# A change to a kernel

A Trainium2 kernel in raw Bass. Each change is traced through the code before it is run; then its result is given, and at the end why.

## The inputs

From the reference program:

~~~python
D_MODEL = 1024
BATCH = 1
SEQ = 256
DEPTH = 2
CTX_LEN = 256
GRID_W = 64
W_A = D_MODEL // 4
A_GROUPS = 4
A_CHUNK = 128
W_B = D_MODEL // 4
CONV_W = 3
HEAD_DIM = 64
W_C = D_MODEL // 2
N_HEADS = W_C // HEAD_DIM
N_KV = 2
WINDOW = 128
BLOCK = 128
MIX_WIDTH = W_A + W_B + W_C
ROPE_BASE = 10000.0
QUARTER = HEAD_DIM // 4
ATTN_SCALE = HEAD_DIM ** -0.5
EPS = 1e-6
SPLITS = (W_A, 2 * W_A, 2 * W_A + W_B, 2 * W_A + 2 * W_B, 2 * W_A + 3 * W_B,
          2 * W_A + 3 * W_B + W_C, 2 * W_A + 3 * W_B + W_C + N_KV * HEAD_DIM)
KV_START = 2 * W_A + 3 * W_B + W_C
IN_COLS = KV_START + 2 * N_KV * HEAD_DIM
N_EXPERTS = 16
N_GROUPS = 4
EXPERTS_PER_GROUP = N_EXPERTS // N_GROUPS
TOP_K = 2
D_EXPERT = 512
kernel_name = "hybrid_parallel_mixer_diffusion_trunk"
_drawn_inputs = setup_inputs
def setup_inputs(seed: int = 0) -> dict:
    key = jax.random.key(seed)
    ks = jax.random.split(key, 24)
    f32 = jnp.float32
    def nrm(k, shape, s):
        return jax.random.normal(k, shape, f32) * s
    return {
        "x": nrm(ks[0], (BATCH, SEQ, D_MODEL), 1.0),
        "c": nrm(ks[1], (BATCH, D_MODEL), 1.0),
        "ctx": nrm(ks[2], (BATCH, CTX_LEN, D_MODEL), 1.0),
        "c_ctx": nrm(ks[3], (D_MODEL,), 1.0),
        "w_mod": nrm(ks[4], (DEPTH, D_MODEL, 6 * D_MODEL), 0.5 * D_MODEL ** -0.5),
        "b_mod": nrm(ks[5], (DEPTH, 6 * D_MODEL), 0.02),
        "norm1_g": 1.0 + nrm(ks[6], (DEPTH, D_MODEL), 0.02),
        "norm2_g": 1.0 + nrm(ks[7], (DEPTH, D_MODEL), 0.02),
        "w_in": nrm(ks[8], (DEPTH, D_MODEL, IN_COLS), D_MODEL ** -0.5),
        "gmlp_g": 1.0 + nrm(ks[9], (DEPTH, W_A), 0.02),
        "w_s": nrm(ks[10], (DEPTH, A_GROUPS, A_CHUNK, A_CHUNK), A_CHUNK ** -0.5),
        "b_s": nrm(ks[11], (DEPTH, A_GROUPS, A_CHUNK), 0.02),
        "conv_w": nrm(ks[12], (DEPTH, CONV_W, W_B), CONV_W ** -0.5),
        "attn_sink": nrm(ks[13], (DEPTH, N_HEADS), 0.5),
        "w_out": nrm(ks[14], (DEPTH, MIX_WIDTH, D_MODEL), MIX_WIDTH ** -0.5),
        "router_w": nrm(ks[15], (D_MODEL, N_EXPERTS), D_MODEL ** -0.5),
        "router_b": nrm(ks[16], (N_EXPERTS,), 0.01),
        "w_gate": nrm(ks[17], (DEPTH, N_EXPERTS, D_MODEL, D_EXPERT), D_MODEL ** -0.5),
        "w_up": nrm(ks[18], (DEPTH, N_EXPERTS, D_MODEL, D_EXPERT), D_MODEL ** -0.5),
        "w_down": nrm(ks[19], (DEPTH, N_EXPERTS, D_EXPERT, D_MODEL), D_EXPERT ** -0.5),
        "final_g": 1.0 + nrm(ks[20], (D_MODEL,), 0.02),
    }
def setup_inputs(seed=0):
    import zlib
    import numpy as np
    out = dict(_drawn_inputs(seed))
    spreads = {}
    factors = {'gmlp_g': 6.049, 'b_s': 8.0, 'attn_sink': 21.756, 'final_g': 8.779}
    for name, (base, spread) in spreads.items():
        noise = np.random.default_rng([zlib.crc32(name.encode()), seed]).standard_normal(out[name].shape)
        drawn = base * np.exp(spread * noise) if base else spread * noise
        out[name] = __import__('jax').numpy.asarray(drawn.astype(out[name].dtype))
    for name, factor in factors.items():
        out[name] = (out[name] * factor).astype(out[name].dtype)
    return out
~~~

## The kernel

This version passes the check below. Parts that the changes do not touch are left out, as marked.

~~~python
from contextlib import ExitStack
import numpy as np
import concourse.bass as bass
from concourse import mybir
F32 = mybir.dt.float32
I32 = mybir.dt.int32
U32 = mybir.dt.uint32
ALU = mybir.AluOpType
ACT = mybir.ActivationFunctionType
AX = mybir.AxisListType.X
P = 128
MB = 1 << 20
# ... lines 13 to 15 left out
SLOTS = 32
RING = 3
MASKED = -1e30
C_ID, C_COS, C_SIN, C_MASK, C_FOLD, C_COUNT = 0, 128, 256, 384, 640, 656
C_PLACE = 788
N_CONST = 789
# ... lines 22 to 35 left out
    ], axis=1).astype(np.float32)
# ... lines 37 to 39 left out
    before = (np.arange(n_experts)[None, :] < np.arange(n_experts + 1)[:, None]).reshape(1, -1)
    return np.concatenate([i < j, np.ones((P, P)), np.tile(before, (P, 1))], axis=1).astype(np.float32)
class Stage:
    def __init__(self, sem, total):
        self.sem, self.total = sem, total
    def at(self, layer, n):
        return layer * self.total + n
# ... lines 47 to 57 left out
        self.eng, self.sem, self.n = eng, sem, 0
# ... lines 59 to 62 left out
    def link(self, ins):
        self.eng.wait_ge(self.sem, self.inc(ins))
def hybrid_trunk(nc, x, c, ctx, c_ctx, w_mod, b_mod, norm1_g, norm2_g, w_in, gmlp_g, w_s, b_s,
                 conv_w, attn_sink, w_out, router_w, router_b, w_gate, w_up, w_down, final_g,
                 consts, rconsts, out):
    DEPTH, D, _ = w_mod.shape
    KD = D // P
    W_A = gmlp_g.shape[1]
    A_GROUPS = w_s.shape[1]
# ... lines 72 to 74 left out
    W_C = NH * HD
# ... lines 76 to 81 left out
    SCALE = HD ** -0.5
    NE = w_gate.shape[1]
    FE = w_gate.shape[3]
    KF = FE // P
    NX, NALL = 2, 4
    MODW = 6 * D
    NTILE = 2 * NALL * P // SLOTS + 2 * NE + 4
    AHEAD = P // SLOTS
    Q = D // AHEAD
    NP = 6 * DEPTH
# ... lines 92 to 97 stand in the diff
    es = ExitStack()
    with es:
        def sb(name, shape, dt=F32):
            return es.enter_context(nc.sbuf_tensor(name, shape, dt))
        def sem(name):
            return es.enter_context(nc.semaphore(name))
        def lsem(name):
            return [sem(f"{name}_{l}") for l in range(DEPTH)]
        mod_d = nc.dram_tensor("mod_rows", [DEPTH, 2, MODW], F32).ap()
        hsort = nc.dram_tensor("h_by_expert", [NTILE * SLOTS, D], F32).ap()
        ysort = nc.dram_tensor("y_by_expert", [NTILE * SLOTS, D], F32).ap()
        SLOT = 2 * KD * FE + KF * D
        big = sb("weight_ring", [P, RING * SLOT])
        xres = sb("residual", [P, NALL, D])
        ybuf = sb("conv_y", [P, D])
        vbuf = sb("gmlp_v", [P, D])
        qkbuf = sb("qk_tokens", [P, NALL * (W_C + 256) + NALL * P])
        qtbuf = sb("q_k_transposed", [P, 4096])
        cst = sb("consts_sb", [P, N_CONST])
        mrow = sb("modulation_sums", [P, MH])
        esum = sb("sink_minus_max", [P, NH])
        wst = sb("w_s_transposed", [P, A_GROUPS, P])
        bsb = sb("b_s_rows", [P, 2, P])
        rwb = sb("router_w_sb", [P, KD, NE])
        mt = sb("layer_columns", [P, 32])
# ... lines 123 to 132 left out
        rsum = sb("prob_sum", [P, 2, NH])
        esink = sb("sink_prob", [P, NH])
        rden = sb("inverse_sum", [P, NH])
# ... lines 136 to 141 stand in the diff
        def gate_half(l, e, n, hf):
            if l + 1 == DEPTH and isinstance(e, int) and e == 2:
                apart = xres[:, NX:NALL, :].rearrange("p t n -> p (t n)") if hf == 0 else qtbuf[:, 2048:4096]
# ... lines 145 to 173 left out
        def hr(l, i):
            return work(l, 10240 + 1024 * i, 1024)
        def prob(l, i):
            return work(l, 10240 + 1024 * i, 1024).rearrange("p (r n) -> p r n", r=2)
        def wmodbuf(m):
# ... lines 179 to 188 stand in the diff
        def logit_quarters(l):
            return work(l, 9744, P)
# ... lines 191 to 195 left out
        rows = qtbuf[:, 0:P]
        ws_raw = qtbuf[:, P:P + 512].rearrange("p (h q) -> p h q", h=A_GROUPS)
# ... lines 198 to 207 left out
        ysb = [qkbuf[:, (8 + i) * Q:(9 + i) * Q] for i in range(2)]
# ... lines 209 to 217 left out
        ones = qkbuf[:, 832:960]
# ... lines 219 to 222 left out
        place = mt[:, 30:31]
        def final_x(t):
            return sums[:, :].rearrange("p (j t n) -> p t j n", j=AHEAD, t=NX)[:, t]
        def quarters_of(ap):
            return ap.rearrange("p (j n) -> p j n", j=AHEAD)
        def pick_bank(T):
            return pb[(6, 7, 2, 3)[T]]
# ... lines 230 to 236 stand in the diff
        pb = [es.enter_context(nc.psum_tensor(f"bank{i}", [P, 512], F32)) for i in range(2)]
        sums = es.enter_context(nc.psum_tensor("bank2to5", [P, 2048], F32))
        pb += [sums[:, i * 512:(i + 1) * 512] for i in range(4)]
        pb += [es.enter_context(nc.psum_tensor(f"bank{i}", [P, 512], F32)) for i in (6, 7)]
# ... lines 241 to 255 left out
        s_rowsp = Stage(sem('s_rows_turned'), 2)
        s_cols = Stage(sem('s_columns_w_s_sink'), 3)
# ... lines 258 to 304 left out
        s_route = Stage(sem('s_mask_tiles_weights'), 3)
        s_slot = Stage(sem("s_slot_numbers"), 1)
        s_tot = Stage(sem("s_tile_total"), 1)
        s_zeros = sem('s_zeros')
        s_hz = sem('s_hsort_zero')
        s_scat = Stage(sem("s_scatter"), 128)
# ... lines 311 to 317 left out
        s_hT = lsem('s_hT')
        s_gu = lsem('s_gateup')
# ... lines 320 to 322 left out
        s_d = lsem('s_down')
        s_y = lsem('s_y')
# ... lines 325 to 332 stand in the diff
        s_g2q = sem('s_g2_quarters')
        s_g2 = Stage(sem("s_g2"), 32)
        s_yg = [Stage(sem(f"s_ygather_{t}"), 32) for t in range(NALL)]
        s_yl = Stage(sem("s_ylow_scaled"), 4)
        s_comb = Stage(sem("s_combined"), 4)
# ... lines 338 to 343 left out
        s_yz = sem("s_ysort_rest")
        s_pl = sem("s_pool_chain")
        s_passed, s_pool_passed = sem("s_passed"), sem("s_pool_passed")
# ... lines 347 to 385 left out
        N_ROWS = MT_GMLP + 2
# ... lines 387 to 550 left out
        def _(pool):
# ... lines 552 to 568 left out
            for l in range(DEPTH):
# ... lines 570 to 585 left out
                if l == 0:
# ... lines 587 to 592 left out
                    for n in range(2 * NE * SLOTS // P, NZ):
                        pool.dma_start(ysort[n * P:(n + 1) * P, :], zeros).then_inc(s_yz, 16)
# ... lines 595 to 597 left out
                if l == 0:
                    pool.wait_ge(s_hz, 16 * NZ)
                    pool.wait_ge(s_yz, 16 * (NZ - 2 * NE * SLOTS // P))
                if l + 1 == DEPTH:
                    nc.gpsimd.memset(ones, 1.0)
                    nc.gpsimd.memset(spread, 0.0).then_inc(s_sp, 1)
                    nc.gpsimd.memset(ysb[0], 0.0).then_inc(s_y[l], 1)
                    continue
                pool.wait_ge(s_slot.sem, s_slot.at(l, 1))
                for t in range(NT[l]):
                    for k in range(2):
                        pool.indirect_dma_start(
                            out=hsort, out_offset=bass.IndirectOffsetOnAxis(ap=posi[:, k, t:t + 1].bitcast(U32), axis=0),
                            in_=h2[:, t, :], in_offset=None).then_inc(s_scat.sem, 16)
                pool.wait_ge(s_scat.sem, s_scat.at(l, 32 * NT[l]))
                pool.wait_ge(s_first.sem, s_first.at(l, s_first.total))
                load_rows(pool, l + 1)
                load_small(pool, l + 1)
                pool.wait_ge(s_tot.sem, s_tot.at(l, 1))
                pairs = pool.value_load(tab[l][0:1, NE + 1:NE + 2], min_val=NE - 2, max_val=NTILE // 2 - 4)
                with pool.Fori(0, pairs) as n:
                    for i in range(2):
                        pool.wait_ge(s_hT[l], n * 2 + (3 + i))
# ... lines 621 to 634 stand in the diff
        @block.scalar
        def _(act):
            def copy_mod(piece):
# ... lines 638 to 641 left out
                    act.wait_ge(s_modw[piece % 2], 32 * n_stored(piece, piece % 2))
                a = 64 * (piece % 2)
# ... lines 644 to 650 stand in the diff
                    for k in range(HK):
                        ins = nc.scalar.activation(ht(l)[:, k, t * P:(t + 1) * P], bank[:, k * P:(k + 1) * P], ACT.Identity,
                                                   scale=a1t[:, s, k:k + 1], bias=sht[:, s, k:k + 1])
                ins.then_inc(s_tA.sem, 1)
            def copy_turned(piece):
                act.wait_ge(s_modt, n_turned(piece + 1))
                for s in range(2):
                    ins = nc.scalar.copy(modt[:, piece // 6, piece % 6, s, :].rearrange("p (h b) -> p h b", h=2),
                                         mod_bank(piece)[:, :].rearrange("p (b q h r) -> p q h b r", b=4, q=2, h=2)[:, piece % 2, :, :, s])
# ... lines 660 to 666 stand in the diff
            for l in range(DEPTH):
                for t in range(NALL):
                    if l > 0:
                        act.wait_ge(s_comb.sem, s_comb.at(l - 1, t + 1))
# ... lines 671 to 674 left out
                    nc.scalar.activation(hr(l, t % 2), xres[:, t, :], ACT.Square, accum_out=st[:, 0, t:t + 1]).then_inc(s_ss.sem, 1)
                    if l > 0 and t == 0:
                        scale_low(l - 1, 2)
                        act.wait_ge(s_cols.sem, s_cols.at(l, 1))
# ... lines 679 to 696 left out
                for n, (kind, i, eng) in enumerate(proj_jobs(l)):
# ... lines 698 to 709 left out
                    N = NT[l] * P
# ... lines 711 to 776 left out
                def columns2(t):
# ... lines 778 to 780 left out
                    nc.scalar.copy(hr(l, t % 2)[:, 0:512], pb[4 + 2 * (t % 2)][:, :]).then_inc(s_h2A.sem, 1)
                for t in range(NT[l]):
                    act.wait_ge(s_ox.sem, s_ox.at(l, NT[l] + t + 1))
                    nc.scalar.activation(h2[:, t, :], xres[:, t, :], ACT.Square, accum_out=st[:, 2, t:t + 1]).then_inc(s_ss2.sem, 1)
# ... lines 785 to 795 left out
                def silu(T):
                    act.wait_ge(s_gu[l], T + 1)
# ... lines 798 to 805 stand in the diff
                        silu(T)
# ... lines 807 to 834 stand in the diff
                nc.scalar.activation(quarters_of(hr(l, t)), final_x(t), ACT.Square, accum_out=st[:, 0, t:t + 1]).then_inc(s_ssf, 1)
        @block.tensor
        def _(pe):
            pe.wait_ge(s_const, 16)
            pe.wait_ge(s_cvec, 32)
            pe.transpose(pb[0][:, 0:16], work(0, 9216, 128)[0:16, :], ident[0:16, 0:16]).then_inc(s_ctp, 1)
# ... lines 841 to 853 left out
            def turn_mod(piece):
                pe.wait_ge(s_mr, piece + 1)
                R = 64 + 64 * (piece % 2)
                for b in range(MH // P):
                    mm = pe.transpose(mod_bank(piece)[:, b * P:b * P + R], mrow[0:R, b * P:(b + 1) * P], ident[0:R, 0:R])
                mm.then_inc(s_modt, 1)
            for l in range(DEPTH):
# ... lines 861 to 871 stand in the diff
                    for hf in range(2):
                        if t >= 2:
                            copied = s_tA if hf == 0 else s_tV
# ... lines 875 to 881 stand in the diff
                        pe.wait_ge(s_hmA, t // NX + 1)
# ... lines 883 to 900 left out
                for n, (kind, i, _) in enumerate(J):
# ... lines 902 to 908 stand in the diff
                    elif kind == "c" and i == 0:
# ... lines 910 to 917 left out
                            pe.wait_ge(s_pV.sem, s_pV.at(l, evacuated(J, n - 3, "V")))
                    N = cols_of[kind][1]
# ... lines 920 to 980 left out
                        pe.wait_ge(s_ptV.sem, s_ptV.at(l, pt_done(l, i, "V")))
# ... lines 982 to 1002 left out
                pe.wait_ge(s_pV.sem, s_pV.at(l, evacuated(J, len(J), "V")))
# ... lines 1004 to 1129 left out
                def add_to_sums(T, last):
                    pe.wait_ge(s_sp, T + 2)
                    pe.wait_ge(s_y[l], T + 2)
                    for t in range(NX):
                        for j in range(AHEAD):
                            mm = pe.matmul(pb[2 + j][:, t * Q:(t + 1) * Q], spread[32 * j:32 * j + 32, t * P:(t + 1) * P], ysb[0][32 * j:32 * j + 32, :],
# ... lines 1136 to 1145 stand in the diff
                    pe.wait_ge(s_route.sem, s_route.at(l, 2))
                    hi = first_tile_index(1)
# ... lines 1148 to 1151 left out
                    lo = 0
                    for e in range(NE):
# ... lines 1154 to 1158 left out
                        lo = hi
                        if e + 2 <= NE:
                            hi = first_tile_index(e + 2)
                    add_to_sums(hi - 1, True)
                    continue
                pe.wait_ge(s_route.sem, s_route.at(l, 2))
                hi = first_tile_index(1)
# ... lines 1166 to 1172 left out
                pick_first(0)
                pick_first(1)
# ... lines 1175 to 1180 stand in the diff
                    gate_up(lo, l + e, e // RING + 1, True)
                    if e == NE - 1:
                        pe.wait_ge(s_tot.sem, s_tot.at(l, 1))
# ... lines 1184 to 1190 stand in the diff
            link = dv.link
            V = nc.vector
            def rows1(l, t):
                dve.wait_ge(s_r1.sem, s_r1.at(l, t + 1))
                if t >= 2:
                    dve.wait_ge(s_ta.sem, s_ta.at(l, 2 * (t - 1)))
                V.tensor_scalar(hr(l, t % 2), xres[:, t, :], st[:, 1, t:t + 1], None, ALU.mult).then_inc(s_hr.sem, 1)
            def add_mod(piece):
                dve.wait_ge(s_mh, piece + 1)
                a = 64 * (piece % 2)
# ... lines 1201 to 1207 stand in the diff
                link(V.tensor_tensor(sht[:, :, :], modt[:, l, 0, :, :], both(MT_BIAS), ALU.add))
                V.scalar_tensor_tensor(out=a1t[:, :, :], in0=a1s[:, :, :], scalar=1.0, in1=both(MT_N1),
                                       op0=ALU.add, op1=ALU.mult).then_inc(s_cols.sem, 1)
# ... lines 1211 to 1221 stand in the diff
                    for k in range(HK):
                        kk = HK + k
# ... lines 1224 to 1239 stand in the diff
                N = NT[l] * P
                if l == 0:
# ... lines 1242 to 1250 left out
                    for s in range(2):
                        for kk in range(HK, KD):
                            h = ht(l)[:, kk, s * NX * P:(s + 1) * NX * P]
                            ins = V.tensor_scalar(h, h, a1t[:, s, kk:kk + 1], sht[:, s, kk:kk + 1], ALU.mult, ALU.add)
                        ins.then_inc(s_hmV, 1)
# ... lines 1256 to 1486 left out
                V.tensor_copy(tab[l][0:1, 0:NE + 1], start_[0:1, :]).then_inc(s_route.sem, 1)
# ... lines 1488 to 1494 left out
                def one_hot():
                    link(V.tensor_tensor(equal, cst[:, C_COUNT + 1:C_COUNT + 1 + SLOTS].unsqueeze(1).unsqueeze(1).broadcast_to([P, 2, NX, SLOTS]),
                                         posf[:, :, 0:NX].unsqueeze(3).broadcast_to([P, 2, NX, SLOTS]), ALU.is_equal))
                    return V.tensor_tensor(onehot, equal[:, 0], equal[:, 1], ALU.add)
# ... lines 1499 to 1505 stand in the diff
                    def choose(a, b):
                        e4 = slots_equal[:, :, :, 0:b - a]
                        link(V.tensor_tensor(e4, counts[:, a:b].unsqueeze(1).unsqueeze(1).broadcast_to([P, 2, T_, b - a]),
                                             posf[:, :, 0:T_].unsqueeze(3).broadcast_to([P, 2, T_, b - a]), ALU.is_equal))
                        V.tensor_tensor(picked[:, :, a:b], e4[:, 0], e4[:, 1], ALU.add).then_inc(s_pick.sem, 1)
                    choose(0, SLOTS)
# ... lines 1512 to 1523 stand in the diff
                V.tensor_reduce(wtk[:, 0, 0:T_], t3(gate), AX, ALU.add).then_inc(s_route.sem, 1)
                def first_rows(T):
                    dve.wait_ge(s_first.sem, s_first.at(l, T + 1))
                    V.transpose(hTe.rearrange("p (b s) -> p b s", b=KD), in_blocks(pick_bank(T)[:, 0:Q], KD)).then_inc(s_hT[l], 1)
                def turn_rows(i, loaded):
                    dve.wait_ge(s_hrow[i], loaded * 64)
                    V.transpose(hTe.rearrange("p (b s) -> p b s", b=KD), in_blocks(hrow[i], KD)).then_inc(s_hT[l], 1)
                def product(T):
                    dve.wait_ge(s_si[l], T + 1)
                    if l + 1 == DEPTH:
                        dve.wait_ge(s_sp, T + 1)
                    elif not isinstance(T, int) or T > 0:
                        dve.wait_ge(s_aT[l], T)
                    V.tensor_tensor(ae, sg, gate_bank(l)[2 * SLOTS:P, 0:Q], ALU.mult).then_inc(s_a[l], 1)
                    dve.wait_ge(s_a[l], T + 1)
                def turn_a():
                    for c in range(2):
                        ins = V.transpose(aTe[c * 2 * SLOTS:(c + 1) * 2 * SLOTS, :].rearrange("p (k s) -> p k s", k=KF),
                                          in_blocks(ae[:, c * P:(c + 1) * P], KF))
                    ins.then_inc(s_aT[l], 1)
                def turn_picked(T):
                    dve.wait_ge(s_pk, T + 1)
                    V.transpose(hTe.rearrange("p (b s) -> p b s", b=KD), in_blocks(pb[6][:, 0:Q], KD)).then_inc(s_hT[l], 1)
                def chain(ins, value):
                    ins.then_inc(s_ch, 1)
                    dve.wait_ge(s_ch, value)
                def next_one_hot(n):
                    chain(V.tensor_scalar(posf[:, :, 0:NX], posf[:, :, 0:NX], -float(SLOTS), None, ALU.add), n + 1)
                    chain(V.tensor_tensor(equal, cst[:, C_COUNT + 1:C_COUNT + 1 + SLOTS].unsqueeze(1).unsqueeze(1).broadcast_to([P, 2, NX, SLOTS]),
                                          posf[:, :, 0:NX].unsqueeze(3).broadcast_to([P, 2, NX, SLOTS]), ALU.is_equal), n + 2)
                    V.tensor_tensor(onehot, equal[:, 0], equal[:, 1], ALU.add).then_inc(s_oh, 1)
# ... lines 1555 to 1567 stand in the diff
                        turn_a()
                        turn_picked(T + 1)
                        next_one_hot(T * 4 + 2)
                        for k in range(2):
                            ins = V.scalar_tensor_tensor(out=hits[:, k], in0=place_rows[:, k], scalar=place, in1=gate_rows[:, k],
# ... lines 1573 to 1575 left out
                        V.tensor_tensor(spread, hits[:, 0], hits[:, 1], ALU.add).then_inc(s_sp, 1)
                        chain(V.tensor_scalar(place, place, float(SLOTS), None, ALU.add), T * 4 + 6)
# ... lines 1578 to 1584 stand in the diff
                    product(T)
                    if T > 0:
                        dve.wait_ge(s_d[l], T)
# ... lines 1588 to 1615 stand in the diff
                dve.wait_ge(s_ssf, NX)
                dve.wait_ge(s_rf, t + 1)
# ... lines 1618 to 1642 left out
~~~

## The check

Each version is built for the chip and then run in the instruction-level simulator with its race detector on. The run must end, and the outputs must be finite and agree with the reference within bounds. A version can fail by a data race, a semaphore race, a deadlock, NaN or inf, wrong values, a read of memory that it has not written, or a refusal by the build. The simulator fills memory that was never written with NaN and refuses most reads of bytes that still belong to an earlier tile.

## Change 1, to the kernel above

~~~diff
--- before.py
+++ after.py
@@ -92,6 +92,7 @@
     HK = KD // 2
     MH = D // 2
     FIRST = 4
+    TAIL = 4
     NZ = NTILE * SLOTS // P
     NT = [NALL if l < DEPTH - 1 else NX for l in range(DEPTH)]
     LEAST = [2 if n == NALL else 1 for n in NT]
@@ -136,6 +137,8 @@
         posf = sb("slot_numbers_f", [P, 2, NALL])
         posi = sb("slot_numbers", [P, 2, NALL], I32)
         wtk = sb("gate_weights", [P, 2, NALL])
+        stored_i = sb("stored_slot_numbers", [P, 2, NX], I32)
+        stored_w = sb("stored_gate_weights", [P, 2, NX])
         tab = [mrow[0:1, 32 * l:32 * l + 32].bitcast(I32) for l in range(DEPTH)]
         def slot(n, a=0, m=SLOT):
             return big[:, (n % RING) * SLOT + a:(n % RING) * SLOT + a + m]
@@ -179,10 +182,18 @@
             a = {2: 2 * SLOT + 4096, 3: KD * win_at["b"]}.get(m, KD * IN_COLS + (m % 2) * HK * D)
             return big[:, a:a + HK * D].rearrange("p (k n) -> p k n", k=HK)
         def ybuf2(t, k):
-            if t == NALL - 1:
-                return qkbuf[:, 1536 + 1024 * k:2560 + 1024 * k]
-            a = 4096 + 1024 * (2 * t + k)
+            a = SLOT + 6144 + 1024 * (2 * t + k) if t < NX else 4096 + 1024 * (2 * (t - NX) + k)
             return big[:, a:a + 1024]
+        tail_diag = [qkbuf[:, 2560 + 512 * i:3072 + 512 * i] for i in range(2)]
+        tail_places = qkbuf[:, 0:512].rearrange("p (k t) -> p k t", k=2)
+        tail_gates = qkbuf[:, 2560:3072].rearrange("p (k t) -> p k t", k=2)
+        tail_hits = qtbuf[:, 3072:3584].rearrange("p (k t) -> p k t", k=2)
+        def tail_spread(c):
+            return qtbuf[:, 2048 + 256 * c:2304 + 256 * c]
+        def result(T, c=None):
+            if c in (0, 1):
+                return qtbuf[:, 3584 + Q * c:3584 + Q * (c + 1)]
+            return ysb[T % 2]
         rt0 = 8192
         def chosen_experts(l):
             return work(l, rt0 + 896, (NALL + 1) * NE)
@@ -230,7 +241,13 @@
         def gate_bank(l):
             return pb[0 if l + 1 < DEPTH else 1]
         def down_bank(l):
-            return pb[4 if l + 1 < DEPTH else 0]
+            return pb[1 if l + 1 < DEPTH else 0]
+        def rows_bank(l):
+            return pb[2 if l == 0 else 0]
+        def w_s_bank(l):
+            return pb[3 if l == 0 else 1]
+        def h1_bank(l, t, hf):
+            return pb[4 + (2 * t + hf + (0 if l == 0 else 2)) % 4]
         def in_blocks(ap, n):
             return ap.rearrange("p (i b) -> p b i", b=n)
         ident = cst[:, C_ID:C_ID + P]
@@ -325,8 +342,9 @@
         s_yd = [sem(f's_ystored_{i}') for i in range(2)]
         s_oh = sem('s_tile_onehot')
         s_pk = sem('s_tile_rows_picked')
-        s_diag = sem('s_diagonals')
-        s_bc, s_bcA = sem('s_token_rows'), sem('s_token_rows_copied')
+        s_diag = Stage(sem('s_diagonals'), 2)
+        s_bc, s_bcA = Stage(sem('s_token_rows'), 2), Stage(sem('s_token_rows_copied'), 2)
+        s_tsp, s_tsum = sem('s_tail_spread'), sem('s_tail_summed')
         s_sp = sem('s_spread_matrix')
         s_sum = sem('s_tile_summed')
         s_ch = sem('s_dve_tile_chain')
@@ -621,14 +639,21 @@
                         for q in range(AHEAD):
                             pool.dma_start(hrow[i][q * SLOTS:(q + 1) * SLOTS, :],
                                            hsort[bass.ds((n * 2 + (AHEAD + i)) * SLOTS, SLOTS), q * Q:(q + 1) * Q]).then_inc(s_hrow[i], 16)
+                def gather(t, numbers):
+                    for k in range(2):
+                        pool.indirect_dma_start(
+                            out=ybuf2(t, k), out_offset=None, in_=ysort,
+                            in_offset=bass.IndirectOffsetOnAxis(ap=numbers[:, k, t:t + 1].bitcast(U32), axis=0)).then_inc(s_yg[t].sem, 16)
+                for i in range(2):
+                    pool.wait_ge(s_yd[i], pairs * 64)
+                pool.sem_inc(s_pool_passed, 1)
+                for t in range(NX):
+                    gather(t, stored_i)
                 for i in range(2):
                     pool.wait_ge(s_yd[i], pairs * 64 + 128)
                 pool.sem_inc(s_pool_passed, 1)
-                for t in range(NT[l]):
-                    for k in range(2):
-                        pool.indirect_dma_start(
-                            out=ybuf2(t, k), out_offset=None, in_=ysort,
-                            in_offset=bass.IndirectOffsetOnAxis(ap=posi[:, k, t:t + 1].bitcast(U32), axis=0)).then_inc(s_yg[t].sem, 16)
+                for t in range(NX, NT[l]):
+                    gather(t, posi)
             for t in range(NX):
                 pool.wait_ge(s_ssf, t + 1)
                 inv_root(st[:, 1, t:t + 1], st[:, 0, t:t + 1], D).then_inc(s_rf, 1)
@@ -644,7 +669,7 @@
                 nc.scalar.copy(mrow[a:a + 64, :], mod_bank(piece)[64 - a:128 - a, :]).then_inc(s_mh, 1)
             def columns1(l, t):
                 act.wait_ge(s_ta.sem, s_ta.at(l, 2 * t + 1))
-                bank, s = pb[4 + (2 * t) % 4], t // NX
+                bank, s = h1_bank(l, t, 0), t // NX
                 if l == 0:
                     ins = nc.scalar.copy(ht(l)[:, 0:HK, t * P:(t + 1) * P], bank[:, :].rearrange("p (k t) -> p k t", k=HK))
                 else:
@@ -660,7 +685,7 @@
                 ins.then_inc(s_modtc, 1)
             def scale_low(l, t):
                 act.wait_ge(s_yg[t].sem, s_yg[t].at(l, 32))
-                nc.scalar.activation(ybuf2(t, 0), ybuf2(t, 0), ACT.Copy, scale=wtk[:, 0, t:t + 1]).then_inc(s_yl.sem, 1)
+                nc.scalar.activation(ybuf2(t, 0), ybuf2(t, 0), ACT.Copy, scale=(stored_w if t < NX else wtk)[:, 0, t:t + 1]).then_inc(s_yl.sem, 1)
             act.wait_ge(s_sctz, 1)
             act.wait_ge(s_ctp, 1)
             nc.scalar.activation(sct[:, :, 0:2], pb[0][:, 0:16].rearrange("p (s k) -> p k s", s=2), ACT.Silu).then_inc(s_sct, 1)
@@ -798,8 +823,8 @@
                     nc.scalar.activation(sg, gate_bank(l)[0:2 * SLOTS, 0:Q], ACT.Silu).then_inc(s_si[l], 1)
                 if l + 1 == DEPTH:
                     for i, row in enumerate((place_rows, gate_rows)):
-                        act.wait_ge(s_bc, i + 1)
-                        nc.scalar.copy(row, pb[7][:, :].rearrange("p (k t) -> p k t", k=2)).then_inc(s_bcA, 1)
+                        act.wait_ge(s_bc.sem, s_bc.at(l, i + 1))
+                        nc.scalar.copy(row, pb[7][:, :].rearrange("p (k t) -> p k t", k=2)).then_inc(s_bcA.sem, 1)
                     act.wait_ge(s_route.sem, s_route.at(l, 2))
                     total = act.value_load(tab[l][0:1, NE:NE + 1], min_val=NE, max_val=NTILE - 8)
                     with act.Fori(0, total) as T:
@@ -807,28 +832,38 @@
                     continue
                 act.sem_inc(s_y[l], 1)
                 act.wait_ge(s_yz, 16 * (NZ - 2 * NE * SLOTS // P))
-                def store_rows(T, i, stored):
+                def store_rows(T, i, stored, c=None):
                     act.wait_ge(s_d[l], T + 1)
                     if stored is not None:
                         act.wait_ge(s_yd[i], stored * 64)
-                    nc.scalar.copy(ysb[i], down_bank(l)[:, 0:Q]).then_inc(s_y[l], 1)
+                    nc.scalar.copy(result(i, c), down_bank(l)[:, 0:Q]).then_inc(s_y[l], 1)
                     act.wait_ge(s_y[l], T + 2)
                     tile_rows = slice(T * SLOTS, (T + 1) * SLOTS) if isinstance(T, int) else bass.ds(T * SLOTS, SLOTS)
                     for q in range(AHEAD):
-                        act.dma_start(ysort[tile_rows, q * Q:(q + 1) * Q], ysb[i][q * SLOTS:(q + 1) * SLOTS, :]).then_inc(s_yd[i], 16)
+                        act.dma_start(ysort[tile_rows, q * Q:(q + 1) * Q], result(i, c)[q * SLOTS:(q + 1) * SLOTS, :]).then_inc(s_yd[i], 16)
                 silu(0)
+                act.wait_ge(s_bc.sem, s_bc.at(l, 2))
+                for i, row in enumerate((tail_places, tail_gates)):
+                    nc.scalar.copy(row, pb[6 + i][:, :].rearrange("p (k t) -> p k t", k=2)).then_inc(s_bcA.sem, 1)
                 for T in range(1, AHEAD):
                     silu(T)
                     store_rows(T - 1, (T - 1) % 2, None if T < 3 else 1)
                 act.wait_ge(s_tot.sem, s_tot.at(l, 1))
                 pairs = act.value_load(tab[l][0:1, NE + 1:NE + 2], min_val=NE - 2, max_val=NTILE // 2 - 4)
-                with act.Fori(0, pairs) as n:
+                with act.Fori(0, pairs - 2) as n:
                     for i in range(2):
                         silu(n * 2 + (4 + i))
                         store_rows(n * 2 + (3 + i), 1 - i, n + (1 + i))
-                store_rows(pairs * 2 + 3, 1, pairs + 1)
-                for t in range(2):
-                    scale_low(l, t)
+                silu(pairs * 2)
+                store_rows(pairs * 2 - 1, 1, pairs - 1)
+                act.wait_ge(s_scat.sem, s_scat.at(l, 32 * NT[l]))
+                for c in range(TAIL - 1):
+                    silu(pairs * 2 + (c + 1))
+                    if c == 2:
+                        scale_low(l, 0)
+                    store_rows(pairs * 2 + c, c % 2, pairs + c // 2, c)
+                store_rows(pairs * 2 + (TAIL - 1), 1, pairs + 1, TAIL - 1)
+                scale_low(l, 1)
             l = DEPTH - 1
             for t in range(NX):
                 act.wait_ge(s_sum, total + 1)
@@ -861,11 +896,11 @@
                 J = proj_jobs(l)
                 def turn_small_rows():
                     pe.wait_ge(s_row.sem, s_row.at(l, 64))
-                    pe.transpose(pb[2][:, 0:N_ROWS], rows[0:N_ROWS, :], ident[0:N_ROWS, 0:N_ROWS]).then_inc(s_rowsp.sem, 1)
+                    pe.transpose(rows_bank(l)[:, 0:N_ROWS], rows[0:N_ROWS, :], ident[0:N_ROWS, 0:N_ROWS]).then_inc(s_rowsp.sem, 1)
                 def turn_w_s():
                     pe.wait_ge(s_small.sem, s_small.at(l, 96))
                     for h in range(A_GROUPS):
-                        mm = pe.transpose(pb[3][:, h * P:(h + 1) * P], ws_raw[:, h, :], ident)
+                        mm = pe.transpose(w_s_bank(l)[:, h * P:(h + 1) * P], ws_raw[:, h, :], ident)
                     mm.then_inc(s_rowsp.sem, 1)
                 def turn_h1(t):
                     pe.wait_ge(s_hr.sem, s_hr.at(l, t + 1))
@@ -875,7 +910,7 @@
                             pe.wait_ge(copied.sem, copied.at(l, t - 1))
                         for k in range(4):
                             kk = 4 * hf + k
-                            mm = pe.transpose(pb[4 + (2 * t + hf) % 4][:, k * P:(k + 1) * P], hr(l, t % 2)[:, kk * P:(kk + 1) * P], ident)
+                            mm = pe.transpose(h1_bank(l, t, hf)[:, k * P:(k + 1) * P], hr(l, t % 2)[:, kk * P:(kk + 1) * P], ident)
                         mm.then_inc(s_ta.sem, 1)
                 def inputs_ready(t):
                     if l == 0:
@@ -902,7 +937,7 @@
                     bank = pb[n % 4]
                     if n == 0:
                         pe.wait_ge(s_cols.sem, s_cols.at(l, 1))
-                    if n == 3:
+                    if n == (3 if l == 0 else 1):
                         pe.wait_ge(s_cols.sem, s_cols.at(l, 2))
                     if kind in ("q", "kv", "v"):
                         inputs_ready(i)
@@ -1136,10 +1171,22 @@
                                            start=False, stop=last and t == NX - 1, tile_position=(32 * j, 0))
                     mm.then_inc(s_sum, 1)
                 def token_rows(i, diag):
-                    pe.wait_ge(s_diag, i + 1)
-                    if i > 0:
-                        pe.wait_ge(s_bcA, i)
-                    pe.matmul(pb[7][:, :], ones, diag, start=True, stop=True).then_inc(s_bc, 1)
+                    pe.wait_ge(s_diag.sem, s_diag.at(l, i + 1))
+                    if l + 1 == DEPTH:
+                        if i > 0:
+                            pe.wait_ge(s_bcA.sem, s_bcA.at(l, i))
+                        pe.matmul(pb[7][:, :], ones, diag, start=True, stop=True).then_inc(s_bc.sem, 1)
+                    else:
+                        pe.matmul(pb[6 + i][:, :], qkbuf[:, 832:960], diag, start=True, stop=True).then_inc(s_bc.sem, 1)
+                def add_tail(c, total):
+                    pe.wait_ge(s_tsp, c + 1)
+                    pe.wait_ge(s_y[l], total + (c - TAIL + 2))
+                    y = result(c, c)
+                    for t in range(NX):
+                        for j in range(AHEAD):
+                            mm = pe.matmul(pb[2 + j][:, t * Q:(t + 1) * Q], tail_spread(c)[32 * j:32 * j + 32, t * P:(t + 1) * P], y[32 * j:32 * j + 32, :],
+                                           start=(c == 0 and t == 0), stop=(c == TAIL - 1 and t == NX - 1), tile_position=(32 * j, 0))
+                    mm.then_inc(s_tsum, 1)
                 if l + 1 == DEPTH:
                     start_sums(2)
                     start_sums(3)
@@ -1175,6 +1222,9 @@
                 gate_up(0, l, 1, True)
                 pick_first(2)
                 pick_first(3)
+                pe.wait_ge(s_hT[l], 2)
+                for i in range(2):
+                    token_rows(i, tail_diag[i])
                 later_tiles(0, hi, l, 1)
                 for e in range(1, NE):
                     lo = hi
@@ -1184,7 +1234,11 @@
                     hi = first_tile_index(e + 1)
                     down(lo - 1, l + e - 1, (e - 1) // RING + 1, False)
                     later_tiles(lo, hi, l + e, e // RING + 1)
+                for c in range(TAIL - 2):
+                    add_tail(c, hi)
                 down(hi - 1, NE - 1 + l, (NE - 1) // RING + 1, False)
+                for c in range(TAIL - 2, TAIL):
+                    add_tail(c, hi)
         @block.vector
         def _(dve):
             dv = Tally(dve, s_dv)
@@ -1201,7 +1255,7 @@
                 V.tensor_tensor(mrow[a:a + 64, :], mrow[a:a + 64, :], mod_bank(piece)[a:a + 64, :], ALU.add).then_inc(s_mr, 1)
             def layer_columns(l):
                 dve.wait_ge(s_rowsp.sem, s_rowsp.at(l, 1))
-                link(V.tensor_copy(mt[:, 0:N_ROWS], pb[2][:, 0:N_ROWS]))
+                link(V.tensor_copy(mt[:, 0:N_ROWS], rows_bank(l)[:, 0:N_ROWS]))
                 both = lambda a: mt[:, a:a + KD].unsqueeze(1).broadcast_to([P, 2, KD])
                 dve.wait_ge(s_modtc, n_turned(6 * l + 2))
                 link(V.tensor_tensor(a1s[:, :, :], modt[:, l, 1, :, :], both(MT_BIAS + KD), ALU.add))
@@ -1211,11 +1265,11 @@
                 dve.wait_ge(s_cols.sem, s_cols.at(l, 1))
             def w_s_and_sink(l):
                 dve.wait_ge(s_rowsp.sem, s_rowsp.at(l, 2))
-                V.tensor_copy(wst[:, :, :], pb[3][:, :].rearrange("p (h q) -> p h q", h=A_GROUPS)).then_inc(s_cols.sem, 1)
+                V.tensor_copy(wst[:, :, :], w_s_bank(l)[:, :].rearrange("p (h q) -> p h q", h=A_GROUPS)).then_inc(s_cols.sem, 1)
                 V.tensor_scalar(nsink[:, :], sinkb[:, :], -1.0, None, ALU.mult).then_inc(s_cols.sem, 1)
             def columns1(l, t):
                 dve.wait_ge(s_ta.sem, s_ta.at(l, 2 * t + 2))
-                bank, s = pb[4 + (2 * t + 1) % 4], t // NX
+                bank, s = h1_bank(l, t, 1), t // NX
                 if l == 0:
                     ins = V.tensor_copy(ht(l)[:, HK:KD, t * P:(t + 1) * P], bank[:, :].rearrange("p (k t) -> p k t", k=HK))
                 else:
@@ -1224,16 +1278,18 @@
                         ins = V.tensor_scalar(ht(l)[:, kk, t * P:(t + 1) * P], bank[:, k * P:(k + 1) * P],
                                               a1t[:, s, kk:kk + 1], sht[:, s, kk:kk + 1], ALU.mult, ALU.add)
                 ins.then_inc(s_tV.sem, 1)
-            def combine(l, t):
+            def both_rows(l, t):
                 dve.wait_ge(s_yg[t].sem, s_yg[t].at(l, 32))
                 dve.wait_ge(s_yl.sem, s_yl.at(l, t + 1))
-                lo, hi = ybuf2(t, 0), ybuf2(t, 1)
-                g2 = vbuf[:, :] if t < NX else ybuf[:, :]
-                link(V.scalar_tensor_tensor(out=lo, in0=hi, scalar=wtk[:, 1, t:t + 1], in1=lo, op0=ALU.mult, op1=ALU.add))
-                if l + 1 < DEPTH and t % 2 == 1:
-                    columns1(l + 1, t // 2)
-                link(V.tensor_tensor(lo, lo, g2, ALU.mult))
-                V.tensor_tensor(xres[:, t, :], xres[:, t, :], lo, ALU.add).then_inc(s_comb.sem, 1)
+                w = stored_w if t < NX else wtk
+                link(V.scalar_tensor_tensor(out=ybuf2(t, 0), in0=ybuf2(t, 1), scalar=w[:, 1, t:t + 1], in1=ybuf2(t, 0), op0=ALU.mult, op1=ALU.add))
+            def add_both(l, t):
+                link(V.tensor_tensor(ybuf2(t, 0), ybuf2(t, 0), vbuf[:, :] if t < NX else ybuf[:, :], ALU.mult))
+                return V.tensor_tensor(xres[:, t, :], xres[:, t, :], ybuf2(t, 0), ALU.add)
+            def add_tail_sums(l, t):
+                dve.wait_ge(s_tsum, TAIL)
+                link(V.tensor_tensor(quarters_of(ybuf2(t, 0)), final_x(t), quarters_of(vbuf[:, :]), ALU.mult))
+                V.tensor_tensor(xres[:, t, :], xres[:, t, :], ybuf2(t, 0), ALU.add).then_inc(s_comb.sem, 1)
                 dve.wait_ge(s_comb.sem, s_comb.at(l, t + 1))
             for l in range(DEPTH):
                 J = proj_jobs(l)
@@ -1499,7 +1555,7 @@
                 if l + 1 == DEPTH:
                     one_hot().then_inc(s_oh, 1)
                     V.tensor_tensor(place_diag.rearrange("p (k t q) -> p k t q", k=2, t=NX), ident.unsqueeze(1).unsqueeze(1).broadcast_to([P, 2, NX, P]),
-                                    posf[:, :, 0:NX].unsqueeze(3).broadcast_to([P, 2, NX, P]), ALU.mult).then_inc(s_diag, 1)
+                                    posf[:, :, 0:NX].unsqueeze(3).broadcast_to([P, 2, NX, P]), ALU.mult).then_inc(s_diag.sem, 1)
                     V.tensor_copy(place, cst[:, C_PLACE:C_PLACE + 1])
                 else:
                     counts = cst[:, C_COUNT + 1:C_COUNT + 1 + P]
@@ -1512,12 +1568,17 @@
                     V.tensor_scalar(posi[:, :, 0:T_], posf[:, :, 0:T_], -1.0, None, ALU.add).then_inc(s_slot.sem, 1)
                     dve.wait_ge(s_slot.sem, s_slot.at(l, 1))
                     choose(SLOTS, P)
-                    twos, half_ = cmp_[0:1, 0:NTILE // 2], cmp_[0:1, 64:65]
-                    link(V.scalar_tensor_tensor(out=twos, in0=cst[0:1, C_COUNT:C_COUNT + NTILE // 2], scalar=2.0,
-                                                in1=start_[0:1, NE:NE + 1].broadcast_to([1, NTILE // 2]), op0=ALU.mult, op1=ALU.is_lt))
+                    twos, half_ = cmp_[:, 0:NTILE // 2], cmp_[:, 64:65]
+                    link(V.scalar_tensor_tensor(out=twos, in0=cst[:, C_COUNT:C_COUNT + NTILE // 2], scalar=2.0,
+                                                in1=start_[:, NE:NE + 1].broadcast_to([P, NTILE // 2]), op0=ALU.mult, op1=ALU.is_lt))
                     link(V.tensor_reduce(half_, twos, AX, ALU.add))
-                    V.tensor_scalar(tab[l][0:1, NE + 1:NE + 2], half_, -2.0, None, ALU.add)
-                    V.tensor_scalar(tab[l][0:1, NE:NE + 1], half_, 2.0, None, ALU.mult).then_inc(s_tot.sem, 1)
+                    V.tensor_scalar(tab[l][0:1, NE + 1:NE + 2], half_[0:1, :], -2.0, None, ALU.add)
+                    V.tensor_scalar(tab[l][0:1, NE:NE + 1], half_[0:1, :], 2.0, None, ALU.mult).then_inc(s_tot.sem, 1)
+                    before = cmp_[:, 65:66]
+                    link(V.tensor_scalar(before, half_, 2.0 * SLOTS, -float(TAIL * SLOTS), ALU.mult, ALU.add))
+                    link(V.tensor_scalar(stored_w[:, :, :], posf[:, :, 0:NX], before, None, ALU.is_le))
+                    link(V.scalar_tensor_tensor(out=stored_i[:, :, :], in0=posf[:, :, 0:NX], scalar=-1.0, in1=stored_w[:, :, :], op0=ALU.add, op1=ALU.mult))
+                    link(V.tensor_scalar(place, cst[:, C_PLACE:C_PLACE + 1], before, None, ALU.add))
                 link(V.tensor_tensor(posm[:, 0:W], himask[:, 0:W], gate[:, 0:W], ALU.mult))
                 link(V.tensor_tensor(gate[:, 0:W], gate[:, 0:W], posm[:, 0:W], ALU.subtract))
                 link(V.tensor_reduce(wtk[:, 1, 0:T_], t3(posm), AX, ALU.add))
@@ -1555,13 +1616,13 @@
                 if l + 1 == DEPTH:
                     dve.wait_ge(s_route.sem, s_route.at(l, 3))
                     V.tensor_tensor(gate_diag.rearrange("p (k t q) -> p k t q", k=2, t=NX), ident.unsqueeze(1).unsqueeze(1).broadcast_to([P, 2, NX, P]),
-                                    wtk[:, :, 0:NX].unsqueeze(3).broadcast_to([P, 2, NX, P]), ALU.mult).then_inc(s_diag, 1)
+                                    wtk[:, :, 0:NX].unsqueeze(3).broadcast_to([P, 2, NX, P]), ALU.mult).then_inc(s_diag.sem, 1)
                     turn_picked(0)
-                    dve.wait_ge(s_diag, 2)
+                    dve.wait_ge(s_diag.sem, s_diag.at(l, 2))
                     next_one_hot(0)
                     dve.wait_ge(s_route.sem, s_route.at(l, 2))
                     total = dve.value_load(tab[l][0:1, NE:NE + 1], min_val=NE, max_val=NTILE - 8)
-                    dve.wait_ge(s_bcA, 2)
+                    dve.wait_ge(s_bcA.sem, s_bcA.at(l, 2))
                     dve.wait_ge(s_g2q, 16 * AHEAD)
                     with dve.Fori(0, total) as T:
                         product(T)
@@ -1578,7 +1639,28 @@
                         dve.wait_ge(s_d[l], T + 1)
                         V.tensor_tensor(ysb[0], down_bank(l)[:, 0:Q], g2q, ALU.mult).then_inc(s_y[l], 1)
                     continue
+                def tail_slots():
+                    dve.wait_ge(s_route.sem, s_route.at(l, 3))
+                    V.tensor_tensor(stored_w[:, :, :], wtk[:, :, 0:NX], stored_w[:, :, :], ALU.mult)
+                    V.memset(qkbuf[:, 832:960], 1.0)
+                    dve.wait_ge(s_hz, 16 * NZ)
+                    dve.wait_ge(s_yz, 16 * (NZ - 2 * NE * SLOTS // P))
+                    for diag, what in zip(tail_diag, (posf, wtk)):
+                        V.tensor_tensor(diag.rearrange("p (k t q) -> p k t q", k=2, t=NX), ident.unsqueeze(1).unsqueeze(1).broadcast_to([P, 2, NX, P]),
+                                        what[:, :, 0:NX].unsqueeze(3).broadcast_to([P, 2, NX, P]), ALU.mult).then_inc(s_diag.sem, 1)
+                def spread_tail(c):
+                    if c == 0:
+                        dve.wait_ge(s_bcA.sem, s_bcA.at(l, 2))
+                        dve.wait_ge(s_scat.sem, s_scat.at(l, 32 * NT[l]))
+                    for k in range(2):
+                        ins = V.scalar_tensor_tensor(out=tail_hits[:, k], in0=tail_places[:, k], scalar=place, in1=tail_gates[:, k],
+                                                     op0=ALU.is_equal, op1=ALU.mult)
+                    link(ins)
+                    V.tensor_tensor(tail_spread(c), tail_hits[:, 0], tail_hits[:, 1], ALU.add).then_inc(s_tsp, 1)
+                    dve.wait_ge(s_tsp, c + 1)
+                    link(V.tensor_scalar(place, place, float(SLOTS), None, ALU.add))
                 first_rows(0)
+                tail_slots()
                 for T in range(AHEAD - 1):
                     dve.wait_ge(s_gu[l], T + 1)
                     first_rows(T + 1)
@@ -1588,28 +1670,48 @@
                     turn_a()
                 dve.wait_ge(s_tot.sem, s_tot.at(l, 1))
                 pairs = dve.value_load(tab[l][0:1, NE + 1:NE + 2], min_val=NE - 2, max_val=NTILE // 2 - 4)
-                with dve.Fori(0, pairs) as n:
+                def later_rows(n, i):
+                    dve.wait_ge(s_gu[l], n * 2 + (4 + i))
+                    turn_rows(i, n + 1)
+                    product(n * 2 + (3 + i))
+                    dve.wait_ge(s_d[l], n * 2 + (3 + i))
+                    turn_a()
+                with dve.Fori(0, pairs - 2) as n:
                     for i in range(2):
-                        dve.wait_ge(s_gu[l], n * 2 + (4 + i))
-                        turn_rows(i, n + 1)
-                        product(n * 2 + (3 + i))
-                        dve.wait_ge(s_d[l], n * 2 + (3 + i))
-                        turn_a()
+                        later_rows(n, i)
+                later_rows(pairs - 2, 0)
+                later_rows(pairs - 2, 1)
+                spread_tail(0)
+                later_rows(pairs - 1, 0)
+                spread_tail(1)
+                later_rows(pairs - 1, 1)
+                spread_tail(2)
+                spread_tail(3)
                 dve.wait_ge(s_gu[l], pairs * 2 + 4)
                 product(pairs * 2 + 3)
                 dve.wait_ge(s_d[l], pairs * 2 + 3)
                 turn_a()
-                if l + 1 < DEPTH:
-                    layer_columns(l + 1)
-                    w_s_and_sink(l + 1)
                 dve.wait_ge(s_g2.sem, s_g2.at(l, 16 * (NT[l] // 2)))
-                for t in range(NT[l]):
-                    combine(l, t)
-                    if l + 1 < DEPTH:
-                        rows1(l + 1, t)
-                if l + 1 < DEPTH:
-                    for t in range(2, NALL):
-                        columns1(l + 1, t)
+                both_rows(l, 0)
+                link(add_both(l, 0))
+                layer_columns(l + 1)
+                w_s_and_sink(l + 1)
+                add_tail_sums(l, 0)
+                both_rows(l, 1)
+                rows1(l + 1, 0)
+                link(add_both(l, 1))
+                columns1(l + 1, 0)
+                add_tail_sums(l, 1)
+                rows1(l + 1, 1)
+                for t in range(NX, NALL):
+                    both_rows(l, t)
+                    if t == NX:
+                        columns1(l + 1, 1)
+                    add_both(l, t).then_inc(s_comb.sem, 1)
+                    dve.wait_ge(s_comb.sem, s_comb.at(l, t + 1))
+                    rows1(l + 1, t)
+                for t in range(NX, NALL):
+                    columns1(l + 1, t)
             l = DEPTH - 1
             dve.wait_ge(s_fg, 16)
             for t in range(NX):
~~~

### Trace

1. The diff, in order.
- Constants: `TAIL = 4`; new SBUF `stored_i`, `stored_w`, 16 bytes per partition each.
- `ybuf2` moves: t<2 to `big` SLOT+6144 onward, t>=2 to `big` 4096..8192.
- New views: `tail_diag` (qkbuf 2560..3584), `tail_places` (qkbuf 0..512), `tail_gates` (qkbuf 2560..3072), `tail_spread` (qtbuf 2048..3072), `tail_hits` (3072..3584), `result` (3584..4096 for c 0 and 1, otherwise `ysb`).
- Banks: layer 0 down bank 4→1; layer 1 rows bank 0, w_s bank 1, h1 banks rotated by two.
- Semaphores: `s_diag`, `s_bc`, `s_bcA` become stages; `s_tsp`, `s_tsum` are new.
- Pool: two gather phases. Scalar: row copies, split tail stores, early `scale_low`.
- Tensor: `token_rows` in layer 0, `add_tail`, and the wait for `s_cols` 2 moves to n == 1 in layer 1.
- Vector: masks, diagonals, spreads, a loop shortened by two pairs, and a new combine order.

2. Tile arithmetic. With half = h, `tab[NE+1]` is h-2 = pairs and `tab[NE]` is 2h = 2·pairs+4. `before` = 64h-128 = 32·(2·pairs), the slots ahead of the last four tiles. `posi` is `posf`-1, so `posf` counts from one and `is_le` keeps exactly the earlier slots. For a tail slot `stored_i` becomes 0 and its weight 0; row 0 belongs to tile 0, stored by then, so 0 times a finite value is added.

3. Scalar store loop. Prologue stores tiles 0,1,2. The Fori does n=0: tiles 3 (slot 1, waits one store) and 4 (slot 0, waits two). Last n=pairs-3: tiles 2·pairs-3 and 2·pairs-2. Then tile 2·pairs-1, slot 1, waits (pairs-1)·64. Tail c=0..3 waits pairs, pairs, pairs+1, pairs+1 times 64 on slots 0,1,0,1. Each equals all prior stores of that slot, so no two stores share a count in flight. Silu runs 0..3, 4..2·pairs-1, 2·pairs, then +1,+2,+3: each once. `pairs` >= 14, so pairs-2 is positive.

4. Can the pool's first wait be met too early? `pairs * 64` on each slot is the even or odd tiles below 2·pairs. The next DMA on that semaphore is issued only after the scalar engine's wait for the same value. The full count means that data landed, so rows below `before` are complete. The gathers touch only those rows and row 0, while later stores touch tail rows: disjoint in DRAM.

5. Does the early gather land on live weights? `ybuf2(0..1)` is ring slot 1, offsets 6144..10240. Layer 0 expert e uses slot e%3: 13→1, 14→2, 15→0. `LEAST` is 2 tiles per expert in layer 0, so the last four tiles belong to experts 14 and 15. Expert 13's down products precede the stores waited for. The t>=2 gathers use slot 0, after all stores. Which layer 1 loads enter slot 1, and on what wait, is in left-out lines.

6. Is `stored_i` ready for pool? It is written after `s_tot` rises, so `s_tot` does not cover it. The `s_yd` wait does: the stores follow `s_d`, which follows `s_aT`, incremented by later vector instructions, and the write itself is linked. `stored_w`'s final multiply follows the wait for `s_route` 3 and precedes those same increments.

7. Layer 0 row broadcast. `s_hT` >= 2 means banks 6 and 7 were read by `first_rows(0)` and `(1)`. Vector order is `first_rows(0)`, `tail_slots`, then wait `s_gu` 1, `first_rows(1)`. Tensor issued `gate_up(0)` and `pick_first(1)` before waiting, so there is no cycle. The ones block is memset before both `s_diag` increments. Scalar copies both rows after `s_bc` 2, so overwriting `tail_diag[0]` with `tail_gates` follows its reader. Diagonals and rows follow waits on `s_hz` and `s_yz`, the zero-fill DMAs.

8. qtbuf. Ranges 2048..3072, 3072..3584 and 3584..4096 are disjoint. Spread and result writes wait `s_scat` 128, all scatters; `rows` and `ws_raw` lie below 640. `spread_tail` links hits, waits `s_tsp`, links `place`. `place` = C_PLACE+`before`, stepping 32, matching tiles 2·pairs+c.

9. `add_tail(c, hi)`. `hi` is the rounded total after `s_tot`. `s_y` starts at 1 and tile T makes it T+2; tile hi-4+c needs hi+c-2, as written. Tensor waits for c=0,1 before `down(hi-1)`: those tiles need silu up to 2·pairs+2, already issued. `scale_low(l, 0)` comes after silu(2·pairs+3), so the vector's last `product` is not blocked; its gather needs only earlier tiles. No cycle.

10. PSUM accumulation. Row tiles j go to distinct banks 2..5. At c=0,t=0 start clears the bank's bits (the Trainium skill's PSUM page), t=1 overwrites clear columns, and c=1..3 add. `down(hi-1)` between them writes bank 1. Banks 2 and 3 were last read by `first_rows(2)` and `(3)`, before this.

11. Next layer's banks. Rows into bank 0: its readers precede `s_aT` of the last tile. w_s into bank 1: `add_tail(3)` waited `s_y` = hi+1, the last evacuation. h1 tile 0 uses 6,7; tile 1 uses 4,5, but `turn_h1(1)` needs `s_hr` 2, from `rows1(l+1, 1)`, after `add_tail_sums(l, 1)`. Job 1 in bank 1 now waits `s_cols` 2. Could job 2 write bank 2 while `add_tail_sums(l, 1)` still reads it? `columns1(l+1, 0)` precedes that read, so it depends on whether `turn_h1(1)` precedes the jobs; that order is in left-out lines. No printed line shows a conflict.

12. Vector combine. Two PSUM inputs? `final_x` is the only one. `both_rows` is linked, `add_both` linked for t<2; for t>=2 `s_comb` is waited. `layer_columns` waits for transposes following `add_tail(3)`, which needs scalar only up to the last store, itself after `scale_low(0)` which needs no vector work from `layer_columns` on. `s_comb` rises 1..4 in order.

13. Remaining doubts: `s_pool_passed` now rises twice and its waiters, if any, are not printed; `cmp_` column 65 rests on a left-out definition. SBUF grows 32 bytes.

14. Weighing: counts, buffers and order close on all printed lines. The riskiest new access is the early gather into ring slot 1, closed by `LEAST` giving two tiles and `pool.wait_ge(s_yd[i], pairs * 64)`. Unseen loads into slot 1 and the layer 1 job order keep some doubt of a race. The forecast is a pass.

Verdict before the run: it passes the check (chance of passing: 73 in 100).

### Result

The version was refused by the build.

~~~text
negative_wait: it waits on a semaphore against a negative constant, or a register that may be negative, for which a chip waits for ever: leave such a wait out: ['Activation_tmp_1448', 'DVE_tmp_7799', 'DVE_tmp_7804', 'PE_tmp_5021', 'PE_tmp_5033']
loaded_wait: it waits on a semaphore against a value that is loaded from memory and that nothing bounds; a chip waits for ever on a negative one: load it with value_load(min_val=, max_val=), which asserts them, or wait against max(value, 0): ['PE_tmp_5021']
~~~

## Trying a fix

The build flags waits whose counts have a negative constant term. On the Vector engine, `later_rows(pairs - 2, i)` makes `turn_rows` wait for 64·pairs-64 and, at i = 0, `s_aT` and `s_d` wait for 2·pairs-1: likely `DVE_tmp_7799` and `DVE_tmp_7804`. On the Scalar engine `pairs - 1` stored rounds again make 64·pairs-64, likely `Activation_tmp_1448`. On the Tensor engine `add_tail` waits for `total - 2` and `total - 1`, likely `PE_tmp_5021` and `PE_tmp_5033`; `loaded_wait` names the first of these also as unbounded. `pairs` is at least 14, so the arithmetic never goes negative, but the build does not credit it. The repair can supply a bounded count from which every wait only adds. A new table column holding h-4 does so and leaves `tab[l]` column NE+1, which Pool reads, unchanged.

~~~diff
--- before.py
+++ after.py
@@ -850,11 +850,12 @@
                     store_rows(T - 1, (T - 1) % 2, None if T < 3 else 1)
                 act.wait_ge(s_tot.sem, s_tot.at(l, 1))
-                pairs = act.value_load(tab[l][0:1, NE + 1:NE + 2], min_val=NE - 2, max_val=NTILE // 2 - 4)
-                with act.Fori(0, pairs - 2) as n:
+                rest = act.value_load(tab[l][0:1, NE + 2:NE + 3], min_val=NE - 4, max_val=NTILE // 2 - 6)
+                pairs = rest + 2
+                with act.Fori(0, rest) as n:
                     for i in range(2):
                         silu(n * 2 + (4 + i))
                         store_rows(n * 2 + (3 + i), 1 - i, n + (1 + i))
                 silu(pairs * 2)
-                store_rows(pairs * 2 - 1, 1, pairs - 1)
+                store_rows(rest * 2 + 3, 1, rest + 1)
                 act.wait_ge(s_scat.sem, s_scat.at(l, 32 * NT[l]))
                 for c in range(TAIL - 1):
@@ -1179,7 +1180,7 @@
                     else:
                         pe.matmul(pb[6 + i][:, :], qkbuf[:, 832:960], diag, start=True, stop=True).then_inc(s_bc.sem, 1)
-                def add_tail(c, total):
+                def add_tail(c, rest):
                     pe.wait_ge(s_tsp, c + 1)
-                    pe.wait_ge(s_y[l], total + (c - TAIL + 2))
+                    pe.wait_ge(s_y[l], rest * 2 + (c + TAIL + 2))
                     y = result(c, c)
                     for t in range(NX):
@@ -1235,9 +1236,10 @@
                     down(lo - 1, l + e - 1, (e - 1) // RING + 1, False)
                     later_tiles(lo, hi, l + e, e // RING + 1)
+                rest = pe.value_load(tab[l][0:1, NE + 2:NE + 3], min_val=NE - 4, max_val=NTILE // 2 - 6)
                 for c in range(TAIL - 2):
-                    add_tail(c, hi)
+                    add_tail(c, rest)
                 down(hi - 1, NE - 1 + l, (NE - 1) // RING + 1, False)
                 for c in range(TAIL - 2, TAIL):
-                    add_tail(c, hi)
+                    add_tail(c, rest)
         @block.vector
         def _(dve):
@@ -1574,4 +1576,5 @@
                     link(V.tensor_reduce(half_, twos, AX, ALU.add))
                     V.tensor_scalar(tab[l][0:1, NE + 1:NE + 2], half_[0:1, :], -2.0, None, ALU.add)
+                    V.tensor_scalar(tab[l][0:1, NE + 2:NE + 3], half_[0:1, :], -4.0, None, ALU.add)
                     V.tensor_scalar(tab[l][0:1, NE:NE + 1], half_[0:1, :], 2.0, None, ALU.mult).then_inc(s_tot.sem, 1)
                     before = cmp_[:, 65:66]
@@ -1670,5 +1673,6 @@
                     turn_a()
                 dve.wait_ge(s_tot.sem, s_tot.at(l, 1))
-                pairs = dve.value_load(tab[l][0:1, NE + 1:NE + 2], min_val=NE - 2, max_val=NTILE // 2 - 4)
+                rest = dve.value_load(tab[l][0:1, NE + 2:NE + 3], min_val=NE - 4, max_val=NTILE // 2 - 6)
+                pairs = rest + 2
                 def later_rows(n, i):
                     dve.wait_ge(s_gu[l], n * 2 + (4 + i))
@@ -1677,13 +1681,13 @@
                     dve.wait_ge(s_d[l], n * 2 + (3 + i))
                     turn_a()
-                with dve.Fori(0, pairs - 2) as n:
+                with dve.Fori(0, rest) as n:
                     for i in range(2):
                         later_rows(n, i)
-                later_rows(pairs - 2, 0)
-                later_rows(pairs - 2, 1)
+                later_rows(rest, 0)
+                later_rows(rest, 1)
                 spread_tail(0)
-                later_rows(pairs - 1, 0)
+                later_rows(rest + 1, 0)
                 spread_tail(1)
-                later_rows(pairs - 1, 1)
+                later_rows(rest + 1, 1)
                 spread_tail(2)
                 spread_tail(3)
~~~

With `rest` = h-4, bounded between 12 and 28, every changed wait adds only non-negative constants: `pairs` is `rest + 2` and the Tensor engine waits for 2·rest+6+c, the same counts as before. The column is written before the increment of `s_tot`, as NE+1 is. New risks are one more Tensor register and a possible unseen user of that column; both look small. The larger risk is a race or stall in the change itself that the refusal hid. Chance of passing: 66 in 100.

The patched version passed the check.

The run confirms that the build accepts these waits and that the check passes; nothing ran on a chip. It does not prove each hunk alone. All wait counts stay the same and no overlap is given up, for one more table column and Tensor register. By the counts in the trace they were never negative, so the patch changes no synchronisation: it writes the same waits in a form that the build can bound, and only the check becomes quiet. "The build flags waits whose counts have a negative constant term" is an inference; the message says "a register that may be negative". The match of its five names to these waits is inferred too. That column NE+2 was free rested on left-out lines.

## Why change 1 failed

The message gives the rule: the build refuses a wait against a register that may be negative, or against a loaded value that nothing bounds. `min_val=NE - 2` kept `pairs` at 14 or more, so (pairs-1)·64 is at least 832, yet such a bound did not satisfy the check once a constant was subtracted. Before the change these loops counted up from 0, and the printed waits on `n` and `pairs` only added. The tail sums with their `total - 2` and `total - 1` did not exist.

On a chip. The build refuses this version, so no program exists and nothing reaches a chip.

The trace in hindsight. The forecast of a pass in step 14 was false. Step 9 left out the deciding check: it computed "`hi+c-2`, as written" and checked it against the tile counts, but did not ask whether the builder could show a register minus 2 to be non-negative. No bound on `hi` stands on the printed lines.

Step 3 did the same with `(pairs-1)·64`: it used `pairs >= 14` only to show the loop count positive. No step expanded `later_rows(pairs - 2, i)` into its wait targets.

The printed code showed the pattern: in the passing lines the register-based waits add, as in `n * 2 + (3 + i)` and `pairs * 64 + 128`. This change brought in `pairs - 1`, `pairs - 2` and `c - TAIL + 2`. The counts recomputed in steps 2, 3 and 9 are right, and the patched version keeps those target values.

To carry over. When a change peels the last trips off a register-bounded loop, expand every wait target passed to the peeled calls. Form each as a bounded, value_load-ed register plus a non-negative constant, since here this build refused subtractions even where the load's bound kept them positive.
